# A change to a kernel

A Trainium2 kernel in raw Bass. Each change is traced through the code before it is run; then its result is given, and at the end why.

## The inputs

From the reference program:

~~~python
D_MODEL = 1024
BATCH = 1
SEQ = 512
DEPTH = 1
A_GROUPS = 4
A_GROUP_DIM = 128
A_WIDTH = A_GROUPS * A_GROUP_DIM
CHUNK = 128
N_HEADS = 4
HEAD_DIM = 128
B_WIDTH = N_HEADS * HEAD_DIM
KV_LATENT = 256
ROT_DIM = HEAD_DIM // 4
IDX_HEADS = 4
IDX_DIM = 64
IDX_ROT = IDX_DIM // 4
TOPK_MAX = 256
Q_BLOCK = 128
ROPE_THETA = 500000.0
N_BRANCHES = 2
PEER_HEADS = 8
PEER_KEY_DIM = 256
PEER_HALF = PEER_KEY_DIM // 2
N_KEYS = 128
N_EXPERTS = N_KEYS * N_KEYS
PEER_TOPK = 16
PEER_BLOCK = 128
EPS = 1e-6
SPLITS = (A_WIDTH, A_WIDTH, B_WIDTH, KV_LATENT, IDX_HEADS * IDX_DIM, IDX_DIM, IDX_HEADS, N_BRANCHES * D_MODEL)
IN_WIDTH = sum(SPLITS)
SPLIT_OFFSETS = tuple(int(o) for o in np.cumsum(SPLITS)[:-1])
D_MIX = D_MODEL
NEG = -1e30
FORCE = 1e6
F_FLOOR = 1e-30
NSA_HEADS = 8
NSA_KV_GROUPS = 2
NSA_HD = 64
CMP_LEN = 32
CMP_STRIDE = 16
CMP_HID = 256
SEL_BLOCK = 64
SEL_TOPK = 16
SEL_QBLOCK = 32
WINDOW = 512
WIN_QBLOCK = 128
HG_HEADS = 4
HG_DK = 128
HG_DV = 128
HG_CHUNK = 64
def setup_inputs(seed=0):
    out = dict(first_inputs(seed))
    for name, value in second_inputs(seed + 1).items():
        if name != "x":
            out[name + "_2"] = value
    return out
def setup_inputs(seed=0):
    import zlib
    import numpy as np
    out = dict(_drawn_inputs(seed))
    spreads = {}
    factors = {'norm1_g': 2.828,
     'v_norm_g': 7.087,
     'v_norm_b': 7.105,
     'kv_norm_g': 8.0,
     'q_norm_g': 8.0,
     'k_norm_g': 8.0,
     'norm2_g': 15.238,
     'ffn1_norm_2': 6.747,
     'mix_norm_2': 4.979,
     'cmp_pos_k_2': 200.0,
     'cmp_pos_v_2': 200.0,
     'hgrn_out_norm_2': 25.679,
     'ffn2_norm_2': 25.129,
     'final_norm_2': 21.615}
    for name, (base, spread) in spreads.items():
        noise = np.random.default_rng([zlib.crc32(name.encode()), seed]).standard_normal(out[name].shape)
        drawn = base * np.exp(spread * noise) if base else spread * noise
        out[name] = __import__('jax').numpy.asarray(drawn.astype(out[name].dtype))
    for name, factor in factors.items():
        out[name] = (out[name] * factor).astype(out[name].dtype)
    return out
~~~

## The kernel

This version passes the check below. Parts that the changes do not touch are left out, as marked.

~~~python
from contextlib import ExitStack
import concourse.bass as bass
from concourse import mybir
from concourse.alu_op_type import AluOpType as ALU
ACT = mybir.ActivationFunctionType
AX = mybir.AxisListType
F32 = mybir.dt.float32
F32R = mybir.dt.float32r
I32 = mybir.dt.int32
U32 = mybir.dt.uint32
P = 128
SEQ = 512
# ... lines 13 to 23 left out
    def sb(self, name, shape, dt=F32):
        return self.ctx.enter_context(self.nc.sbuf_tensor(name, shape, dt))
# ... lines 26 to 105 left out
def ffn_stage(nc, first, name, hT, x_hi, x_lo, up_w, down_w, norm_g, then_load=None, final=None):
    R = 3
    turn = first.loads
    n_up, n_hid = up_w.shape[0], up_w.shape[0] // 2
    n_all = n_up + n_hid
    with ExitStack() as ctx:
# ... lines 112 to 119 left out
        banks = [c.ps(f"{name}_bank{f}", [P, SEQ]) for f in range(KC)]
# ... lines 121 to 127 left out
        if final is not None:
# ... lines 129 to 133 left out
            sums, spread = banks[0][:, :TILES], banks[1]
            evicted, squared, summed, mean, root, inverse, spread_done, normed, stored, const = final_sems = [
# ... lines 136 to 154 left out
        with nc.Block() as block:
            @block.sync
            def _(sp):
# ... lines 158 to 167 left out
                if final is not None:
                    for f in range(KC):
                        sp.wait_ge(normed, f + 1)
# ... lines 171 to 181 left out
            def _(act):
# ... lines 183 to 193 left out
                for j in range(n_hid):
# ... lines 195 to 200 left out
                    act.copy(g_hi[:, j, :], prod[:, j % 2, :]).then_inc(hid_high, 1)
# ... lines 202 to 213 left out
            def _(dve):
# ... lines 215 to 255 left out
                if final is not None:
# ... lines 257 to 263 left out
                    for f in range(KC):
                        dve.scalar_tensor_tensor(hT[:, f, :], hT[:, f, :], last_gain[:, f:f + 1], spread[:],
                                                 ALU.mult, ALU.mult).then_inc(normed, 1)
# ... lines 267 to 323 left out
class PanelStream:
# ... lines 325 to 380 left out
    def high_part(self, act, g, k):
# ... lines 382 to 384 left out
        act.copy(self.hi[:, s, :], self.raw[s]).then_inc(self.high, 1)
# ... lines 386 to 392 left out
    def low(self, eng, g, k):
        s = k % RING
        eng.wait_ge(self.high, g * RING + (k + 1))
        eng.tensor_tensor(self.lo[:, s, :], self.raw[s], self.hi[:, s, :].bitcast(F32), ALU.subtract
                          ).then_inc(self.split, 1)
# ... lines 398 to 408 left out
class Attention:
    def __init__(self, c, name, units, ident, banks=2):
        self.units, self.ident, self.banks = units, ident, banks
# ... lines 412 to 422 left out
        (self.scored, self.maxed, self.shifted, self.exped, self.turned, self.copied, self.weighted,
         self.inverted, self.gated, self.stored) = self.sems = [
            c.sem(f"{name}_{x}") for x in ("scored", "maxed", "shifted", "exped", "turned", "copied",
                                           "weighted", "inverted", "gated", "stored")]
        self.gated_units = 0
    def vector(self, dve, beside=None):
        n = len(self.units)
        for i in range(n + 3):
            if i < n:
                u, w = self.units[i], self.units[i]["width"]
                dve.wait_ge(self.scored, i + 1)
                if i >= 2:
                    dve.wait_ge(self.exped, i - 1)
                dve.tensor_tensor_reduce(out=self.biased[:, i % 2, :w], in0=self.s_ps[i % 2][:, :w], in1=u["bias"],
                                         scale=1.0, scalar=-3.0e38, op0=ALU.add, op1=ALU.max,
                                         accum_out=self.top[:, i:i + 1]).then_inc(self.maxed, 1)
                dve.wait_ge(self.maxed, i + 1)
                dve.tensor_scalar(self.shift[:, i:i + 1], self.top[:, i:i + 1], -u["scale"], None, ALU.mult
                                  ).then_inc(self.shifted, 1)
            if beside is not None:
                beside(i)
            if i >= 3:
# ... lines 445 to 449 left out
                if u["gate"] is not None:
                    self.gated_units += 1
                    dve.tensor_tensor(inverse, inverse, u["gate"], ALU.mult).then_inc(self.gated, 1)
                    dve.wait_ge(self.gated, self.gated_units)
# ... lines 454 to 461 left out
    def scalar(self, act, beside=None):
        n = len(self.units)
        for i in range(n + 1):
            if i < n:
# ... lines 466 to 469 left out
                act.activation(self.probs[:, i % 2, :w], self.biased[:, i % 2, :w], ACT.Exp, scale=self.units[i]["scale"],
                               bias=self.shift[:, i:i + 1], accum_out=self.total[:, i:i + 1]
                               ).then_inc(self.exped, 1)
            if i >= 1:
# ... lines 474 to 477 left out
                act.copy(self.probsT[:, j % 2, :w], self.t_ps[j % self.banks][:, :w]).then_inc(self.copied, 1)
            if beside is not None:
                beside(i)
    def tensor(self, pe, beside=None, between=None):
        n = len(self.units)
        for i in range(n + 2):
            if i < n:
# ... lines 485 to 487 left out
                pe.matmul(self.s_ps[i % 2][:, :u["width"]], u["q"], u["k"], start=True, stop=True
                          ).then_inc(self.scored, 1)
            if between is not None:
                between(i)
            if 1 <= i <= n:
                j = i - 1
                pe.wait_ge(self.exped, j + 1)
                if j >= self.banks:
                    pe.wait_ge(self.copied, j - self.banks + 1)
# ... lines 497 to 502 left out
            if i >= 2:
                j = i - 2
                u = self.units[j]
                pe.wait_ge(self.copied, j + 1)
# ... lines 507 to 513 left out
def norm_and_project(nc, first, name, hT, x_hi, x_lo, gain, w, dst, plain, then_load=None, x_landed=None, ring=None,
# ... lines 515 to 517 left out
    turn = first.loads
    with ExitStack() as ctx:
# ... lines 520 to 537 left out
        def high_part(act, k):
            if k == 0:
                act.wait_ge(first.landed, 16 * turn)
# ... lines 541 to 544 left out
            act.copy(hi[k % R], raw_of(k)).then_inc(high, 1)
# ... lines 546 to 549 left out
        with nc.Block() as block:
# ... lines 551 to 568 left out
            def _(act):
# ... lines 570 to 583 left out
                for k in range(n):
                    if k + 5 < n:
                        high_part(act, k + 5)
                    if k < KC:
                        act.wait_ge(norm.xn_ready, k + 1)
                        act.copy(x_hi[:, k, :], norm.xn[:, k % 2, :]).then_inc(norm.x_high, 1)
# ... lines 590 to 594 left out
            def _(dve):
# ... lines 596 to 609 left out
                def x_low(kc):
                    dve.wait_ge(norm.x_high, kc + 1)
                    dve.tensor_tensor(x_lo[:, kc, :], norm.xn[:, kc % 2, :], x_hi[:, kc, :].bitcast(F32),
                                      ALU.subtract).then_inc(norm.x_split, 1)
# ... lines 614 to 643 left out
def project_onto(nc, first, name, x_hi, x_lo, w, hT, then_load):
    n, R, BANKS = w.shape[0], RING, 4
    turn = first.loads
    with ExitStack() as ctx:
# ... lines 648 to 656 left out
        with nc.Block() as block:
# ... lines 658 to 665 left out
            def _(act):
                for k in range(n):
                    if k == 0:
                        act.wait_ge(first.landed, 16 * turn)
# ... lines 670 to 673 left out
                    act.copy(hi[:, k % R, :], raw_of(k)).then_inc(high, 1)
# ... lines 675 to 699 left out
A_GROUPS = 4
# ... lines 701 to 703 left out
IDX_DIM = 64
TILES = SEQ // P
# ... lines 706 to 709 left out
U0, V0, Q0, C0, QI0, KI0, WI0 = 0, 4, 8, 12, 14, 16, 17
# ... lines 711 to 737 left out
class Gates:
    def __init__(self, c, first, w, x_hi, x_lo, out, result):
        self.first, self.turn = first, first.loads + 1
# ... lines 741 to 757 left out
    def high_part(self, act, k):
        if k == 0:
            act.wait_ge(self.first.landed, 16 * self.turn)
# ... lines 761 to 764 left out
        act.copy(self.hi[:, k % 2, :], self.raw_of(k)).then_inc(self.high, 1)
    def low(self, pool, k):
        pool.wait_ge(self.high, k + 1)
        pool.tensor_tensor(self.lo[:, k % 2, :], self.raw_of(k), self.hi[:, k % 2, :].bitcast(F32), ALU.subtract
                           ).then_inc(self.split, 1)
# ... lines 770 to 779 left out
    def evict(self, act, ps, stored, k):
# ... lines 781 to 783 left out
        act.copy(self.out[:, k % 2, :], ps[k % 2][:]).then_inc(self.evicted, 1)
# ... lines 785 to 787 left out
def prepare_and_select(nc, smalls, gs, gs_stored, proj, kT, vv, wi, ident, select, ya_hi, ya_lo):
    with ExitStack() as ctx:
# ... lines 790 to 796 left out
        cos = [c.sb(f"m1_cos{i}", [P, SEQ]) for i in range(2)]
        sq = c.sb("m1_sq", [P, 3 + N_HEADS, SEQ])
        ang = [sq[:, 2 + N_HEADS, :], c.sb("m1_ang", [P, SEQ])[:]]
        N_SUMS = TILES * (2 + N_HEADS)
        ms = c.sb("m1_ms", [P, N_SUMS])
        rstd = c.sb("m1_rstd", [P, N_SUMS])
        vn = c.sb("m1_vn", [P, TILES, SEQ])
        relu = vn
# ... lines 805 to 810 stand in the diff
        gs_ps = [c.ps(f"gs_ps{i}", [P, SEQ]) for i in range(2)]
# ... lines 812 to 818 stand in the diff
        JOBS = (["rot_qi0", "rot_qi1", "rot_ki", "wi"] + [f"logits{n}" for n in range(4)] + ["sums"]
# ... lines 820 to 826 stand in the diff
        N_FIRST = SUMS_OF["k"]
        def bank(x):
            return job_banks[NUM[x] % 2]
        with nc.Block() as block:
            @block.sync
            def _(sp):
                gs.load(sp, 2)
                gs.load(sp, 3)
                for k in range(gs.n):
                    gs.store(sp, gs_stored, k)
                    if k + 4 < gs.n:
                        gs.load(sp, k + 4)
            @block.gpsimd
            def _(pool):
                def causal(t):
                    pool.wait_ge(S["added"], IDX_HEADS * t)
                    diagonal = select[:, t, t * P:(t + 1) * P]
                    pool.affine_select(out=diagonal, in_=diagonal, compare_op=ALU.is_ge, fill=FUTURE, base=0,
                                       pattern=[[-1, P]], channel_multiplier=1).then_inc(S["causal"], 1)
                def gated_low(g):
                    pool.wait_ge(S["half"], g + 1)
                    pool.tensor_tensor(ya_lo[:, g, :], proj[:, U0 + g, :], ya_hi[:, g, :].bitcast(F32),
                                       ALU.subtract).then_inc(S["low"], 1)
# ... lines 850 to 853 left out
                                   pattern=[[-1, P]], channel_multiplier=1).then_inc(S["const"], 1)
                pool.wait_ge(small, smalls.count)
                pool.affine_select(out=wsT[:], in_=wsT[:], compare_op=ALU.is_ge, fill=0.0, base=0,
                                   pattern=[[0, A_GROUPS], [1, P]], channel_multiplier=-1
                                   ).then_inc(S["masked"], 1)
                pool.wait_ge(S["vt"], TILES)
                pool.memset(select[:, 0, :P], 0.0).then_inc(S["causal"], 1)
                pool.wait_ge(S["causal"], 1)
                pool.affine_select(out=select[:, 0, :P], in_=select[:, 0, :P], compare_op=ALU.is_ge, fill=MASKED,
                                   base=0, pattern=[[-1, P]], channel_multiplier=1).then_inc(S["causal"], 1)
                gs.low(pool, 2)
                causal(1)
                gs.low(pool, 3)
                causal(2)
                gs.low(pool, 4)
                causal(3)
# ... lines 870 to 877 stand in the diff
            @block.scalar
            def _(act):
                def evict_and_split(k):
                    gs.evict(act, gs_ps, gs_stored, k)
                    if k + 2 < gs.n:
                        gs.high_part(act, k + 2)
                def rectify(n):
                    w = (units[n][0] + 1) * P
                    act.wait_ge(job, NUM[f"logits{n}"] + 1)
                    if n >= 4:
                        act.wait_ge(S["added"], n - 3)
                    act.activation(relu[:, n % 4, :w], bank(f"logits{n}")[:, :w], ACT.Relu, scale=float(IDX_DIM) ** -0.5
                                   ).then_inc(S["relu"], 1)
                def square(i, tile):
                    act.activation(sq[:, i, :], tile, ACT.Square).then_inc(S["sq"], 1)
                def gated_high(g):
                    act.wait_ge(S["gated"], g + 1)
                    act.copy(ya_hi[:, g, :], proj[:, U0 + g, :]).then_inc(S["half"], 1)
                act.activation(proj[:, V0:V0 + 4, :], proj[:, V0:V0 + 4, :], ACT.Gelu_apprx_tanh
                               ).then_inc(S["gelu"], 1)
                for n, kind in enumerate((R64, R128)):
                    act.wait_ge(S["angle"], n + 1)
                    act.activation(sin[kind][:], ang[kind], ACT.Sin).then_inc(S["sines"], 1)
                    act.activation(cos[kind][:], ang[kind], ACT.Sin, scale=0.5).then_inc(S["sines"], 1)
                act.activation(proj[:, U0:U0 + 4, :], proj[:, U0:U0 + 4, :], ACT.Gelu_apprx_tanh
                               ).then_inc(S["gelu"], 1)
                evict_and_split(0)
                square(0, proj[:, C0, :])
                square(1, proj[:, C0 + 1, :])
                for h in range(N_HEADS):
                    square(2 + h, proj[:, Q0 + h, :])
                for n in range(4):
                    rectify(n)
                evict_and_split(1)
                act.wait_ge(S["ln_var"], 1)
                act.activation(sd[:], sd[:], ACT.Sqrt).then_inc(S["ln_sd"], 1)
                rectify(4)
                rectify(5)
                act.wait_ge(S["ms"], 1)
                act.activation(ms[:, :N_FIRST], ms[:, :N_FIRST], ACT.Sqrt).then_inc(S["root"], 1)
                evict_and_split(2)
                for n in range(6, 10):
                    rectify(n)
                evict_and_split(3)
# ... lines 922 to 939 stand in the diff
                evict_and_split(14)
                evict_and_split(15)
            @block.vector
            def _(dve):
                done, done_norms = [0], [0]
                def then(instruction):
                    done[0] += 1
                    instruction.then_inc(seq, 1)
                    dve.wait_ge(seq, done[0])
                def take(x):
                    dve.wait_ge(job, NUM[x] + 1)
                TWO_PI_1, TWO_PI_2 = 6.28125, 1.9353071795e-3
                ROUND = 12582912.0
                def angle(kind):
                    a = ang[kind]
                    then(dve.tensor_scalar(a, pos[:], inv[:, kind:kind + 1], None, ALU.mult))
                    then(dve.tensor_scalar(turns[:], a, 1.0 / (2 * 3.141592653589793), ROUND, ALU.mult, ALU.add))
                    then(dve.tensor_scalar(turns[:], turns[:], -ROUND, None, ALU.add))
                    then(dve.scalar_tensor_tensor(a, turns[:], -TWO_PI_1, a, ALU.mult, ALU.add))
                    then(dve.scalar_tensor_tensor(a, turns[:], -TWO_PI_2, a, ALU.mult, ALU.add))
                    dve.tensor_scalar(a, a, 3.1415925, -3.1415925, ALU.min, ALU.max).then_inc(S["angle"], 1)
                def cosine(n, kind):
                    dve.wait_ge(S["sines"], 2 * n + 2)
                    then(dve.tensor_tensor(cos[kind][:], cos[kind][:], cos[kind][:], ALU.mult))
                    then(dve.tensor_scalar(cos[kind][:], cos[kind][:], -2.0, 1.0, ALU.mult, ALU.add))
                def normed(x, tile, gain):
                    take(f"rstd_{x}")
                    dve.scalar_tensor_tensor(tile, tile, gain, bank(f"rstd_{x}")[:], ALU.mult, ALU.mult
                                             ).then_inc(S["normed"], 1)
                    done_norms[0] += 1
                    dve.wait_ge(S["normed"], done_norms[0])
                    dve.sem_inc(took, 1)
                def rope(x, tile, kind):
                    take(x)
                    then(dve.tensor_tensor(tile, tile, cos[kind][:], ALU.mult))
                    dve.tensor_tensor(turned[:], bank(x)[:], sin[kind][:], ALU.mult).then_inc(took, 1)
                    dve.wait_ge(took, TOOK[x])
                    then(dve.tensor_tensor(tile, tile, turned[:], ALU.add))
                def score(n):
                    t, h = units[n]
                    w = (t + 1) * P
                    dve.wait_ge(S["relu"], n + 1)
                    if h == 0:
                        dve.tensor_scalar(select[:, t, :w], relu[:, n % 4, :w], wi[:, t, h:h + 1], None, ALU.mult
                                          ).then_inc(S["added"], 1)
                    else:
                        dve.wait_ge(S["added"], n)
                        dve.scalar_tensor_tensor(select[:, t, :w], relu[:, n % 4, :w], wi[:, t, h:h + 1],
                                                 select[:, t, :w], ALU.mult, ALU.add).then_inc(S["added"], 1)
                def search(t, rounds):
                    w = (t + 1) * P
                    for _ in range(rounds):
                        then(dve.max(best[:], select[:, t, :w]))
                        then(dve.match_replace(select[:, t, :w], best[:], select[:, t, :w], TAKEN))
                def found(t):
                    w = (t + 1) * P
# ... lines 996 to 1003 stand in the diff
                    dve.wait_ge(S["z"], g + 1)
                    dve.tensor_tensor(proj[:, U0 + g, :], proj[:, U0 + g, :], banks[g][:], ALU.mult
                                      ).then_inc(S["gated"], 1)
                dve.wait_ge(smalls.positions, 32)
                then(dve.tensor_copy(pos[:], posi[:]))
                angle(R64)
                angle(R128)
                cosine(0, R64)
                rope("rot_qi0", proj[:, QI0, :], R64)
                rope("rot_qi1", proj[:, QI0 + 1, :], R64)
                rope("rot_ki", proj[:, KI0, :], R64)
                take("wi")
                dve.tensor_scalar(wi[:], bank("wi")[:].rearrange("p (t n) -> p t n", t=TILES)[:, :, 0:IDX_HEADS],
                                  float(IDX_HEADS) ** -0.5, None, ALU.mult).then_inc(took, 1)
                dve.wait_ge(took, TOOK["wi"])
                for t in range(TILES):
                    dve.wait_ge(S["vt"], t + 1)
                    then(dve.bn_stats(stats[:, t, :], banks[t][:]))
                    then(dve.bn_aggr(mv[:, t, :], stats[:, t, :]))
                dve.tensor_scalar(sd[:], mv[:, :, 1], EPS, None, ALU.add).then_inc(S["ln_var"], 1)
                cosine(1, R128)
# ... lines 1025 to 1027 left out
                dve.wait_ge(S["causal"], 2 + 1)
                search(1, 8)
                take("sums")
                dve.tensor_scalar(ms[:, :TILES], bank("sums")[:, :TILES], 1.0 / KV_LATENT, EPS, ALU.mult, ALU.add
                                  ).then_inc(seq, 1)
                done[0] += 1
                dve.tensor_scalar(ms[:, TILES:N_FIRST], bank("sums")[:, TILES:N_FIRST], 1.0 / P, EPS, ALU.mult, ALU.add
                                  ).then_inc(S["ms"], 1)
                dve.wait_ge(seq, done[0])
                dve.wait_ge(S["ms"], 1)
                dve.sem_inc(took, 1)
                for n in range(4, 8):
                    score(n)
# ... lines 1041 to 1046 stand in the diff
                dve.wait_ge(S["root"], 1)
                dve.reciprocal(rstd[:, :N_FIRST], ms[:, :N_FIRST]).then_inc(S["rstd"], 1)
                found(1)
                dve.wait_ge(S["causal"], 2 + 2)
                search(2, 2)
                take("rstd_c")
                for k in range(2):
                    last = dve.scalar_tensor_tensor(proj[:, C0 + k, :], proj[:, C0 + k, :], gains[:, k:k + 1],
                                                    bank("rstd_c")[:], ALU.mult, ALU.mult)
                last.then_inc(S["normed"], 1)
                done_norms[0] += 1
                dve.wait_ge(S["normed"], done_norms[0])
                dve.sem_inc(took, 1)
                search(2, 2)
# ... lines 1061 to 1077 stand in the diff
                                  ).then_inc(S["ms"], 1)
                dve.wait_ge(S["ms"], 2)
                dve.sem_inc(took, 1)
                dve.wait_ge(S["causal"], 2 + 3)
                search(3, 1)
                dve.wait_ge(S["root"], 2)
                dve.reciprocal(rstd[:, N_FIRST:], ms[:, N_FIRST:]).then_inc(S["rstd"], 1)
# ... lines 1085 to 1111 stand in the diff
                at = [0]
                def parts(count):
                    for _ in range(count):
                        gs.part(pe, gs_ps, at[0] // KC, at[0] % KC)
                        at[0] += 1
                def start(x):
                    if NUM[x] >= 2:
# ... lines 1119 to 1124 stand in the diff
                    instruction.then_inc(job, 1)
                def sums(out, squares):
                    for t in range(TILES):
                        for i, n in enumerate(squares):
                            last = pe.matmul(out[:, t:t + 1], sq[:, n, t * P:(t + 1) * P], ones[:, 0:1],
                                             start=i == 0, stop=i == len(squares) - 1)
                    return last
                def spread(x):
                    start(f"rstd_{x}")
                    for t in range(TILES):
                        first = SUMS_OF[x] + t
                        last = pe.matmul(bank(f"rstd_{x}")[:, t * P:(t + 1) * P],
                                         rstd[:, first:first + 1].broadcast_to([P, P]), ident[:], start=True, stop=True)
                    finish(last)
                def turn(x, kind, tile):
                    start(x)
                    finish(pe.matmul(bank(x)[:], rot[:, kind, :], tile, start=True, stop=True))
                def logits(n):
                    t, h = units[n]
                    x = f"logits{n}"
                    start(x)
                    half = slice(IDX_DIM * (h % 2), IDX_DIM * (h % 2 + 1))
                    finish(pe.matmul(bank(x)[:, :(t + 1) * P], proj[half, QI0 + h // 2, t * P:(t + 1) * P],
                                     proj[half, KI0, :(t + 1) * P], start=True, stop=True))
                def gating(g):
                    pe.matmul(banks[g][:], ones[0:1, :], bs[:, g, :].unsqueeze(1).broadcast_to([1, TILES, P]),
                              start=True, stop=False, skip_group_check=True)
                    for t in range(TILES):
                        last = pe.matmul(banks[g][:, t * P:(t + 1) * P], vn[:, t, g * P:(g + 1) * P], wsT[:, g, :],
                                         start=False, stop=t == TILES - 1, skip_group_check=True)
                    last.then_inc(S["z"], 1)
                pe.wait_ge(small, smalls.count)
                turn("rot_qi0", R64, proj[:, QI0, :])
                turn("rot_qi1", R64, proj[:, QI0 + 1, :])
                parts(3)
                pe.wait_ge(S["const"], 3)
                pe.wait_ge(S["gelu"], 1)
                for t in range(TILES):
                    for f in range(4):
# ... lines 1164 to 1186 stand in the diff
                    logits(n)
# ... lines 1188 to 1243 stand in the diff
def turn_to_features(nc, name, tok, n, hi, lo, ident):
    with ExitStack() as ctx:
        c = Chip(nc, ctx)
        banks = [c.ps(f"{name}_bank{i}", [P, SEQ]) for i in range(4)]
        turned, high, low = (c.sem(f"{name}_{x}") for x in ("turned", "high", "low"))
        with nc.Block() as block:
            @block.tensor
            def _(pe):
                for f in range(n):
                    if f >= 4:
                        pe.wait_ge(low, f - 3)
                    for t in range(TILES):
                        last = pe.transpose(banks[f % 4][:, t * P:(t + 1) * P], tok[:, t, f * P:(f + 1) * P],
# ... lines 1257 to 1259 left out
            def _(act):
                for f in range(n):
                    act.wait_ge(turned, f + 1)
                    act.copy(hi[:, f, :], banks[f % 4][:]).then_inc(high, 1)
            @block.vector
            def _(dve):
                for f in range(n):
                    dve.wait_ge(high, f + 1)
                    dve.tensor_tensor(lo[:, f, :], banks[f % 4][:], hi[:, f, :].bitcast(F32), ALU.subtract
                                      ).then_inc(low, 1)
    clear_semaphores(nc, [turned, high, low])
# ... lines 1271 to 1289 left out
def merge_branches(nc, first, w, gates, then_load, ya_hi, ya_lo, yb_hi, yb_lo, m_hi, m_lo):
    with ExitStack() as ctx:
        c = Chip(nc, ctx)
        R = 3
        turn = first.loads
# ... lines 1295 to 1302 left out
        S = {x: c.sem(f"mg_{x}") for x in ("high", "split", "product", "gated", "a", "b", "merged", "m_high", "m_split")}
        def raw_of(n):
            return raw[:, n % R, :] if n else first.raw[:]
        with nc.Block() as block:
# ... lines 1307 to 1319 left out
            def _(act):
                def high(n):
                    if n == 0:
                        act.wait_ge(first.landed, 16 * turn)
# ... lines 1324 to 1327 left out
                    act.copy(hi[:, n % R, :], raw_of(n)).then_inc(S["high"], 1)
                def gated(n):
                    act.wait_ge(gate_landed[n % R], 16 * (n // R + 1))
                    act.activation(gate[:, n % R], gate[:, n % R], ACT.Sigmoid).then_inc(S["gated"], 1)
# ... lines 1332 to 1334 left out
                for n in range(KC):
# ... lines 1336 to 1340 left out
                    act.copy(m_hi[:, n, :], m[:, n % 2, :]).then_inc(S["m_high"], 1)
# ... lines 1342 to 1348 left out
            def _(dve):
                for n in range(KC):
                    now = gate[:, n % R]
                    dve.wait_ge(S["product"], n + 1)
                    dve.wait_ge(S["gated"], n + 1)
# ... lines 1354 to 1377 left out
def first_mixer(nc, first, gains, x_landed, hT, x_hi, x_lo, d):
    with ExitStack() as ctx:
        c = Chip(nc, ctx)
        ya_hi, ya_lo, yb_hi, yb_lo = (c.sb(x, [P, 4, SEQ], F32R) for x in ("ya_hi", "ya_lo", "yb_hi", "yb_lo"))
        with ExitStack() as inner:
# ... lines 1383 to 1386 left out
            kT = c.sb("m1_kT", [P, SEQ])
            vv = c.sb("m1_vv", [P, TILES, P])
# ... lines 1389 to 1393 left out
            with ExitStack() as preparing:
                gs = Gates(Chip(nc, preparing), first, d["w_gates"], x_hi, x_lo, gs_out, d["gates"])
# ... lines 1396 to 1403 left out
                clear_semaphores(nc, gs.sems)
            def wait_gates_and_load(sp):
                for s in range(2):
                    sp.wait_ge(gs_stored[s], 16 * gs.n // 2)
                first.load(sp, d["w_merge"][0])
            attend_selected(nc, proj, kT, vv, select, ident, yb_hi, yb_lo, wait_gates_and_load)
# ... lines 1410 to 1414 left out
PEER_HEADS = 8
N_KEYS = 128
PEER_TOPK = 16
# ... lines 1418 to 1420 left out
def route_tokens(nc, stream, units, qT, keys, keys_landed, iota, packed, chosen, parted):
    with ExitStack() as ctx:
# ... lines 1423 to 1433 left out
        half = c.sb("rt_half", [P, 2, PEER_HEADS, PEER_TOPK], U32)
# ... lines 1435 to 1441 left out
        banks = [c.ps(f"rt_bank{i}", [P, SEQ]) for i in range(4)]
# ... lines 1443 to 1446 left out
        S = {x: c.sem(f"rt_{x}") for x in ("const", "scored", "copied", "searched", "seq", "shifted",
                                           "exped", "resulted", "turned", "stored", "listed")}
        with nc.Block() as block:
# ... lines 1450 to 1468 left out
            def _(pe):
                pe.wait_ge(keys_landed, 16)
                pe.wait_ge(S["const"], 2)
                def turn(t):
                    pe.wait_ge(S["resulted"], t + 1)
                    if t >= 1:
                        pe.wait_ge(S["stored"], t)
                    for i in range(3):
                        last = pe.transpose(out_ps[:, i * P:(i + 1) * P],
                                            result[:, i].rearrange("p h k -> p (h k)"), ident[:])
                    last.then_inc(S["turned"], 1)
                def score(t):
                    for i in range(HALVES):
                        if i % 4 == 0 and t >= 1:
                            pe.wait_ge(S["copied"], 4 * (t - 1) + i // 4 + 1)
                        last = pe.matmul(banks[i // 4][:, (i % 4) * P:(i % 4 + 1) * P],
                                         qT[:, i, t * P:(t + 1) * P], keys[:, i, :], start=True, stop=True)
                        if i % 4 == 3:
                            last.then_inc(S["scored"], 1)
# ... lines 1488 to 1499 left out
            def _(act):
                def copy_scores(t):
                    for b in range(4):
                        act.wait_ge(S["scored"], 4 * t + b + 1)
                        if t >= 2:
                            act.wait_ge(S["searched"], t - 1)
                        act.copy(sub[:, t % 2, 4 * b:4 * b + 4, :].rearrange("p i n -> p (i n)"), banks[b][:]
                                 ).then_inc(S["copied"], 1)
# ... lines 1508 to 1528 left out
            def _(dve):
# ... lines 1530 to 1563 left out
                for t in range(TILES):
                    dve.wait_ge(S["copied"], 4 * t + 4)
# ... lines 1566 to 1600 left out
def build_routing(nc, stream, done, iota, packed, routing, load_ahead):
# ... lines 1602 to 1608 left out
    with ExitStack() as ctx:
# ... lines 1610 to 1614 left out
        banks = [c.ps(f"br_bank{i}", [P, 4, N_KEYS]) for i in range(4)]
        stream.take_banks(c, "bs")
        S = {x: c.sem(f"br_{x}") for x in ("picked", "hots", "product", "taken", "stored0", "stored1")}
# ... lines 1618 to 1701 left out
def combine_experts(nc, stream, ahead, hT, hidden, routing, chosen, parted, table, gathered, down_w, then_load):
    J = RING
    n_panels = hidden.shape[0]
    pairs_of = n_panels // (2 * J)
    with ExitStack() as ctx:
# ... lines 1707 to 1727 left out
        with nc.Block() as block:
# ... lines 1729 to 1733 left out
            def _(sp):
                def body(p, n, i):
                    j, half = i % J, i // J
                    if j == 0:
                        sp.wait_ge(prod_done, n + J)
                        sp.dma_start(route[:, half], routing_of(routing, n, J)).then_inc(r_landed[half], 16)
# ... lines 1740 to 1753 left out
            def _(act):
                def body(p, n, i):
# ... lines 1756 to 1758 left out
                    act.copy(b_hi[:, j, :], b_raw[j]).then_inc(b_high, 1)
                    act.wait_ge(prod_done, n + 1 + 2 * J)
                    act.copy(g_hi[:, j, :], prod[:, i % 2, :]).then_inc(hid_high, 1)
                pairs(act, body)
            @block.vector
            def _(dve):
# ... lines 1765 to 1768 left out
                def body(p, n, i):
                    j, half = i % J, i // J
                    dve.wait_ge(h_landed[j], p * 32 + 16 * (half + 1))
                    if j == 0:
                        dve.wait_ge(r_landed[half], p * 16 + 16)
# ... lines 1774 to 1798 left out
                added = 0
# ... lines 1800 to 1914 left out
NSA_HD = 64
# ... lines 1916 to 1931 left out
def project_and_compress(nc, first, gain, hT, x_hi, x_lo, d, proj, hg, f, qp, rstd, vsel, vwin, gates, o_tok, ident, far):
    scale = float(NSA_HD) ** -0.5
# ... lines 1934 to 1947 left out
    with ExitStack() as ctx:
# ... lines 1949 to 1974 left out
        S = {x: c.sem(f"cp_{x}") for x in (
            "high", "split", "product", "taken", "plain_high", "plain_split",
            "w", "hturned", "hidden", "const", "scaling", "biases", "turned", "copied", "gates", "gated", "blocks",
            "part_used", "hid", "gelu", "kc", "kcopied", "scored", "seq", "shifted", "exped", "weights", "pturned", "pcopied",
            "out", "stored", "lb", "lb_shift", "lb_exp", "sig", "nsig", "silu", "f", "key", "query")}
# ... lines 1980 to 1989 left out
        def bank(k):
            return (*panel_ps, *turn_ps, pT_ps[0])[k] if k < EARLY else panel_ps[k % 3]
# ... lines 1992 to 1995 left out
        with nc.Block() as block:
# ... lines 1997 to 2045 left out
            def _(pe):
# ... lines 2047 to 2057 left out
                def turn(t):
                    if t == 0:
                        pe.wait_ge(S["const"], 4)
                        pe.wait_ge(S["taken"], 5)
                    if t >= 2:
                        pe.wait_ge(S["copied"], t - 1)
                    for i, tile in enumerate((VSEL, VWIN, GL)):
                        last = pe.transpose(turn_ps[t % 2][:, i * P:(i + 1) * P], proj[:, tile, t * P:(t + 1) * P],
                                            ident[:])
                    last.then_inc(S["turned"], 1)
# ... lines 2068 to 2209 left out
            def _(dve):
                done = [0]
                def then(instruction):
                    done[0] += 1
                    instruction.then_inc(S["seq"], 1)
                    dve.wait_ge(S["seq"], done[0])
# ... lines 2216 to 2224 left out
                def take(k):
                    dve.wait_ge(S["product"], k + 1)
                    if NQ0 <= (NSA_ORDER[k] if k < n_nsa else -1) < NQ0 + 4:
                        r = NSA_ORDER[k] - NQ0
                        dve.scalar_tensor_tensor(place_of(k), bank(k)[:], qscale[:, r:r + 1], rstd[:], ALU.mult, ALU.mult
                                                 ).then_inc(S["taken"], 1)
                    else:
                        dve.tensor_tensor(place_of(k), bank(k)[:], rstd[:], ALU.mult).then_inc(S["taken"], 1)
# ... lines 2233 to 2285 left out
                        dve.tensor_copy(vwin[:, t, :], turn_ps[t % 2][:, P:2 * P]).then_inc(S["copied"], 1)
# ... lines 2287 to 2355 left out
def attend_and_recur(nc, att, c, w_hg, then_load, proj, hg, f, qp, rstd, ident, out_norm, o_tok, x_hi, x_lo):
# ... lines 2357 to 2378 left out
    S = {x: c.sem(f"hg_{x}") for x in (
        "high", "split", "product", "taken", "gate", "gain", "zeros", "masks", "v_turned", "v_copied", "paired", "same", "scored", "doubled", "keys_doubled", "masked",
        "k_turned", "k_copied", "added", "state", "whole", "squared", "mean", "root", "inverse", "normed",
        "y_turned", "y", "y_high", "y_low", "o_turned", "o_high", "o_low")}
# ... lines 2383 to 2391 left out
    BANK_OF_K, BANK_OF_WRITE, BANK_OF_TILE, BANK_OF_O = (0, 1, 0), (0, 1, 1), (1, 0, 0, 1), (0, 1, 0, 1)
# ... lines 2393 to 2400 left out
    def halves(x, size, e):
        half = x.shape[1] // 2
# ... lines 2403 to 2405 left out
    with nc.Block() as block:
# ... lines 2407 to 2415 left out
        def _(pool):
# ... lines 2417 to 2428 left out
            def double_keys(m, e):
# ... lines 2430 to 2434 left out
                half = total.shape[1] // 2
# ... lines 2436 to 2451 left out
        def _(pe):
# ... lines 2453 to 2523 left out
            def whole_tile(t):
                bank = ps[BANK_OF_TILE[t]]
# ... lines 2526 to 2579 left out
        def _(act):
            def square(t):
                act.wait_ge(S["whole"], t + 1)
                bank = ps[BANK_OF_TILE[t]]
# ... lines 2584 to 2624 left out
        def _(dve):
            def take(k):
                dve.wait_ge(S["product"], k + 1)
                dve.tensor_tensor(hg[:, HG_LAST[k], :], panel_ps[:], rstd[:], ALU.mult).then_inc(S["taken"], 1)
# ... lines 2629 to 2633 left out
            def double(m, e):
# ... lines 2635 to 2638 left out
                half = total.shape[1] // 2
# ... lines 2640 to 2656 left out
            def step(t):
                dve.wait_ge(S["added"], t + 1)
                bank = ps[BANK_OF_WRITE[t]]
# ... lines 2660 to 2675 left out
            def gated(t):
# ... lines 2677 to 2722 left out
def second_mixer(nc, first, gains, hT, x_hi, x_lo, d):
    with ExitStack() as ctx:
# ... lines 2725 to 2727 left out
        proj = c.sb("n_proj", [P, N_PROJ2, SEQ])
# ... lines 2729 to 2735 left out
        def unit(t, h, branch):
# ... lines 2737 to 2739 left out
            return dict(q=proj[part, NQ0 + h % 4, t * P:(t + 1) * P], k=proj[part, keys, :w], width=w,
                        bias=far[:, at:at + w], v=lambda b: values[:, b, part], dv=NSA_HD, add=True,
# ... lines 2742 to 2749 left out
def build_program(nc, a, out):
    with ExitStack() as ctx:
# ... lines 2752 to 2756 left out
        a["gates"] = nc.dram_tensor("gates", [2 * KC, P, SEQ], F32).ap()
# ... lines 2758 to 2788 left out
    for kind, half, heads in ((0, 16, (0,)), (1, 8, (0, 64))):
# ... lines 2790 to 2843 left out
def kernel(**inputs):
# ... lines 2845 to 2849 left out
    for name, value in laid_out(inputs).items():
        value = np.ascontiguousarray(value)
# ... lines 2852 to 2858 left out
~~~

## The check

Each version is built for the chip and then run in the instruction-level simulator with its race detector on. The run must end, and the outputs must be finite and agree with the reference within bounds. A version can fail by a data race, a semaphore race, a deadlock, NaN or inf, wrong values, a read of memory that it has not written, or a refusal by the build. The simulator fills memory that was never written with NaN and refuses most reads of bytes that still belong to an earlier tile.

## Change 1, to the kernel above

~~~diff
--- before.py
+++ after.py
@@ -805,6 +805,7 @@
         stats = c.sb("m1_stats", [P, TILES, 6])
         mv = c.sb("m1_mv", [P, TILES, 2])
         sd = c.sb("m1_sd", [P, TILES])
+        off = c.sb("m1_off", [P, TILES])
         best = c.sb("m1_best", [P, 8])
         turned = c.sb("m1_turned", [P, SEQ])
         banks = [c.ps(f"m1_bank{i}", [P, SEQ]) for i in range(4)]
@@ -812,7 +813,7 @@
         job_banks = [c.ps(f"m1_job{i}", [P, SEQ]) for i in range(2)]
         S = {x: c.sem(f"m1_{x}") for x in (
             "const", "masked", "gelu", "vt", "ln_var", "ln_sd", "vnorm", "seq", "sq", "job", "took", "ms", "root", "rstd",
-            "half", "angle", "sines", "normed", "gated", "low", "z", "relu", "added", "causal", "scored")}
+            "half", "angle", "sines", "normed", "off", "centred", "gated", "low", "z", "relu", "added", "causal", "scored", "copied")}
         small, job, took, seq = smalls.landed, S["job"], S["took"], S["seq"]
         R128, R64 = 0, 1
         units = [(t, h) for t in range(1, TILES) for h in range(IDX_HEADS)]
@@ -820,7 +821,7 @@
                 + [f"logits{n}" for n in range(4, 12)]
                 + ["rstd_c", "rstd_q0", "rstd_q1", "k", "rstd_q2", "vv", "rstd_q3", "sum_k",
                    "rot_q0", "rstd_k", "rot_q1", "rot_q2", "rot_k", "rot_q3"])
-        TAKEN_BY_DVE = [x for x in JOBS if "logits" not in x]
+        TAKEN_BY_DVE = [x for x in JOBS if "logits" not in x and x not in ("k", "vv")]
         NUM = {x: i for i, x in enumerate(JOBS)}
         TOOK = {x: i + 1 for i, x in enumerate(TAKEN_BY_DVE)}
         SUMS_OF = {"c": 0, **{f"q{h}": TILES * (1 + h) for h in range(N_HEADS)}, "k": TILES * (1 + N_HEADS)}
@@ -870,8 +871,8 @@
                 for k in range(5, 14):
                     gs.low(pool, k)
                 gated_low(0)
+                gated_low(1)
                 gs.low(pool, 14)
-                gated_low(1)
                 gs.low(pool, 15)
                 gated_low(2)
                 gated_low(3)
@@ -922,18 +923,27 @@
                 rectify(10)
                 rectify(11)
                 evict_and_split(4)
+                act.wait_ge(S["off"], 1)
+                act.wait_ge(S["added"], 12)
+                for t in range(TILES):
+                    act.activation(vn[:, t, :], banks[t][:], ACT.Identity, bias=off[:, t:t + 1], scale=sd[:, t:t + 1]
+                                   ).then_inc(S["centred"], 1)
                 evict_and_split(5)
-                act.wait_ge(took, TOOK["k"])
+                act.wait_ge(job, NUM["k"] + 1)
+                act.copy(kT[:], bank("k")[:]).then_inc(S["copied"], 1)
+                act.wait_ge(S["copied"], 1)
                 square(2 + N_HEADS, kT[:])
                 evict_and_split(6)
+                act.wait_ge(job, NUM["vv"] + 1)
+                act.copy(vv[:].rearrange("p t n -> p (t n)"), bank("vv")[:]).then_inc(S["copied"], 1)
                 evict_and_split(7)
                 act.wait_ge(S["ms"], 2)
                 act.activation(ms[:, N_FIRST:], ms[:, N_FIRST:], ACT.Sqrt).then_inc(S["root"], 1)
                 for k in range(8, 12):
                     evict_and_split(k)
                 gated_high(0)
+                gated_high(1)
                 evict_and_split(12)
-                gated_high(1)
                 evict_and_split(13)
                 gated_high(2)
                 gated_high(3)
@@ -996,8 +1006,7 @@
                     dve.tensor_scalar(select[:, t, :w], select[:, t, :w], (TAKEN + FUTURE) / 2, MASKED, ALU.is_gt,
                                       ALU.mult).then_inc(S["scored"], 1)
                 def value(t):
-                    then(dve.tensor_scalar(vn[:, t, :], banks[t][:], mv[:, t, 0:1], sd[:, t:t + 1], ALU.subtract,
-                                           ALU.mult))
+                    dve.wait_ge(S["centred"], t + 1)
                     then(dve.tensor_tensor(vn[:, t, :], vn[:, t, :], vg[:], ALU.mult))
                     dve.tensor_tensor(vn[:, t, :], vn[:, t, :], vb[:], ALU.add).then_inc(S["vnorm"], 1)
                 def gated(g):
@@ -1041,6 +1050,7 @@
                     search(1, 1)
                 dve.wait_ge(S["ln_sd"], 1)
                 then(dve.reciprocal(sd[:], sd[:]))
+                dve.scalar_tensor_tensor(off[:], mv[:, :, 0], -1.0, sd[:], ALU.mult, ALU.mult).then_inc(S["off"], 1)
                 for n in range(8, 12):
                     score(n)
                     search(1, 1)
@@ -1061,17 +1071,11 @@
                 normed("q0", proj[:, Q0, :], gains[:, 2:3])
                 search(2, 2)
                 normed("q1", proj[:, Q0 + 1, :], gains[:, 2:3])
-                search(2, 2)
-                take("k")
-                dve.tensor_copy(kT[:], bank("k")[:]).then_inc(took, 1)
-                search(2, 2)
+                search(2, 3)
                 normed("q2", proj[:, Q0 + 2, :], gains[:, 2:3])
-                search(2, 2)
-                take("vv")
-                dve.tensor_copy(vv[:].rearrange("p t n -> p (t n)"), bank("vv")[:]).then_inc(took, 1)
-                search(2, 2)
+                search(2, 3)
                 normed("q3", proj[:, Q0 + 3, :], gains[:, 2:3])
-                search(2, 2)
+                search(2, 4)
                 found(2)
                 take("sum_k")
                 dve.tensor_scalar(ms[:, N_FIRST:], bank("sum_k")[:, :TILES], 1.0 / P, EPS, ALU.mult, ALU.add
@@ -1085,27 +1089,27 @@
                 rope("rot_q0", proj[:, Q0, :], R128)
                 value(0)
                 search(3, 1)
-                value(1)
-                search(3, 2)
-                value(2)
                 normed("k", kT[:], gains[:, 3:4])
                 search(3, 1)
-                value(3)
                 rope("rot_q1", proj[:, Q0 + 1, :], R128)
+                value(1)
                 search(3, 1)
                 rope("rot_q2", proj[:, Q0 + 2, :], R128)
+                value(2)
                 search(3, 1)
                 rope("rot_k", kT[:], R128)
+                value(3)
+                search(3, 1)
+                rope("rot_q3", proj[:, Q0 + 3, :], R128)
                 search(3, 2)
                 gated(0)
-                search(3, 1)
+                search(3, 2)
                 gated(1)
-                rope("rot_q3", proj[:, Q0 + 3, :], R128)
                 search(3, 2)
                 gated(2)
-                search(3, 1)
+                search(3, 2)
                 gated(3)
-                search(3, 3)
+                search(3, 2)
                 found(3)
             @block.tensor
             def _(pe):
@@ -1119,6 +1123,8 @@
                         previous = JOBS[NUM[x] - 2]
                         if "logits" in previous:
                             pe.wait_ge(S["relu"], int(previous[6:]) + 1)
+                        elif previous in ("k", "vv"):
+                            pe.wait_ge(S["copied"], 1 if previous == "k" else 2)
                         else:
                             pe.wait_ge(took, TOOK[previous])
                 def finish(instruction):
@@ -1164,23 +1170,23 @@
                         last = pe.transpose(banks[t][:, f * P:(f + 1) * P], proj[:, V0 + f, t * P:(t + 1) * P],
                                             ident[:])
                     last.then_inc(S["vt"], 1)
-                parts(5)
+                parts(6)
                 turn("rot_ki", R64, proj[:, KI0, :])
                 parts(1)
                 start("wi")
                 for t in range(TILES):
                     last = pe.transpose(bank("wi")[:, t * P:(t + 1) * P], proj[:, WI0, t * P:(t + 1) * P], ident[:])
                 finish(last)
-                parts(3)
+                parts(5)
                 pe.wait_ge(took, TOOK["wi"])
                 for n in range(4):
                     logits(n)
-                    parts(1)
+                    parts(2)
                 start("sums")
                 pe.wait_ge(S["sq"], 2 + N_HEADS)
                 sums(bank("sums")[:, :TILES], (0, 1))
                 for h in range(N_HEADS):
-                    parts(1)
+                    parts(2)
                     last = sums(bank("sums")[:, TILES * (1 + h):TILES * (2 + h)], (2 + h,))
                 finish(last)
                 for n in range(4, 12):
@@ -1188,56 +1194,56 @@
                     parts(2)
                 pe.wait_ge(S["rstd"], 1)
                 spread("c")
+                parts(2)
+                spread("q0")
                 parts(3)
-                spread("q0")
-                parts(4)
                 spread("q1")
-                parts(4)
+                parts(3)
                 pe.wait_ge(S["normed"], 1)
                 start("k")
                 for k in range(2):
                     last = pe.matmul(bank("k")[:], wuk[:, k, :], proj[:, C0 + k, :], start=k == 0, stop=k == 1)
                 finish(last)
-                parts(5)
+                parts(3)
                 spread("q2")
-                parts(5)
+                parts(3)
                 start("vv")
                 for t in range(TILES):
                     for k in range(2):
                         last = pe.matmul(bank("vv")[:, t * P:(t + 1) * P], proj[:, C0 + k, t * P:(t + 1) * P],
                                          wuv[:, k, :], start=k == 0, stop=k == 1)
                 finish(last)
-                parts(5)
+                parts(3)
                 spread("q3")
-                parts(5)
+                parts(3)
                 start("sum_k")
                 pe.wait_ge(S["sq"], 3 + N_HEADS)
                 finish(sums(bank("sum_k"), (2 + N_HEADS,)))
-                parts(3)
+                parts(2)
                 pe.wait_ge(S["normed"], 2)
                 turn("rot_q0", R128, proj[:, Q0, :])
                 parts(4)
                 pe.wait_ge(S["rstd"], 2)
                 spread("k")
-                parts(4)
+                parts(5)
                 pe.wait_ge(S["normed"], 2 + N_HEADS - 1)
                 turn("rot_q1", R128, proj[:, Q0 + 1, :])
-                parts(4)
+                parts(6)
                 turn("rot_q2", R128, proj[:, Q0 + 2, :])
-                parts(4)
+                parts(6)
                 pe.wait_ge(S["normed"], 2 + N_HEADS)
                 turn("rot_k", R128, kT[:])
-                parts(4)
+                parts(6)
+                turn("rot_q3", R128, proj[:, Q0 + 3, :])
+                parts(5)
                 pe.wait_ge(S["masked"], 1)
                 pe.wait_ge(S["vnorm"], TILES)
                 gating(0)
-                parts(4)
+                parts(5)
                 gating(1)
-                parts(4)
-                turn("rot_q3", R128, proj[:, Q0 + 3, :])
-                parts(4)
+                parts(5)
                 gating(2)
-                parts(4)
+                parts(5)
                 gating(3)
                 parts(gs.n * KC - at[0])
     clear_semaphores(nc, [*S.values(), smalls.landed, smalls.positions])
~~~

### Trace

1. The hunks in order.
   - `m1_off` [P, 4] fp32 is added in SBUF.
   - Semaphores `off`, `centred` and `copied` join `S`.
   - "k" and "vv" leave `TAKEN_BY_DVE`, which renumbers `TOOK`.
   - On Pool, `gated_low(1)` moves before `gs.low(pool, 14)`.
   - On ScalarE, four Identity activations go from `banks[t]` to `vn`. The `kT` and `vv` copies from `bank("k")` and `bank("vv")` move here, and `gated_high(1)` moves before `evict_and_split(12)`.
   - On VectorE, `value` waits on `centred`, `off` is computed, the two copies go, and the searches, values, ropes and gated calls are reordered.
   - On TensorE, `start` gets a branch for "k"/"vv". Every `parts(...)` count is redistributed, and `rot_q3` moves before `gating(0)`.

2. Are the new operands legal and written? `off` is written by `dve.scalar_tensor_tensor(off[:], mv[:, :, 0], -1.0, sd[:], ...)`, after `then(dve.reciprocal(sd[:], sd[:]))` has waited on `seq`. ScalarE waits `S["off"]` >= 1 before it reads `off` and `sd`. The Trainium skill's ScalarE page gives ACTIVATE per-partition [128,1] scale and bias operands, and ScalarE may read PSUM. The value x·sd − mean·sd is the old (x − mean)·sd. This closes.

3. `relu = vn`: can ScalarE overwrite scores that are still being read? There are 3·4 = 12 units, and the last read of `relu` increments `added` to 12. ScalarE waits `act.wait_ge(S["added"], 12)` before writing `vn`. VectorE computes `off` before `score(8)`, and `rectify(10)` and `rectify(11)` precede the ScalarE wait, so that wait makes no circle of its own.

4. Is the PSUM side of `banks[t]` ordered? VectorE's `bn_stats` reads precede `off`, the ScalarE reads follow it, and `value(t)` waits `centred` t+1. TensorE's gating waits `vnorm` 4, so the banks are free by then.

5. Job numbers: the rot_qi0, rot_qi1, rot_ki and wi jobs are 0..3, logits0..3 are 4..7, sums is 8, logits4..11 are 9..16, rstd_c is 17, rstd_q0 is 18, rstd_q1 is 19, k is 20, rstd_q2 is 21, vv is 22, rstd_q3 is 23, sum_k is 24, and the rest follow to rot_q3 at 30. `start("vv")` waits `copied` 1, and `start("sum_k")` waits `copied` 2; both share bank 0 with their predecessor. VectorE's new take order (c, q0, q1, q2, q3, sum_k, rot_q0, k, rot_q1, rot_q2, rot_k, rot_q3) agrees with `TOOK` 6..17. `copied` is incremented only by ScalarE, in order, with a wait between the two. `square(2 + N_HEADS, kT[:])` waits `copied` 1. Closed.

6. The `parts` counts remain. `gs.part(pe, gs_ps, at[0] // KC, at[0] % KC)` has KC = 1024/128 = 8, so panel k begins at part 8k, and 16 panels make 128 parts. The body of `part` is left out, but `self.hi` and `self.lo` have two slots (`k % 2`), and panel k's slots are filled by `high_part(k)`, called in `evict_and_split(k - 2)`, and by `gs.low(pool, k)`. `gs_ps[k % 2]` is also emptied by `evict(k - 2)`. Panel k therefore cannot correctly start before those.

7. The running count on TensorE is as follows.
   - `parts(3)` gives 3, `parts(6)` gives 9, `parts(1)` gives 10, and `parts(5)` gives 15.
   - The loop over logits 0..3 with `parts(2)` gives 23.
   - The loop in sums, four of `parts(2)`, gives 31.
   - In the loop over n = 4..11, the first trip issues `logits(4)`, then parts 31 and 32.

8. Part 16 (panel 2) falls after `logits(0)`. It needs `evict_and_split(0)`, which precedes the squares and every `rectify`, and `gs.low(pool, 2)`, which waits only on `vt` and earlier things. Parts 0..7 are already issued. Fine.

9. Part 24 (panel 3) falls in the sums loop at h = 0 (parts 23 and 24). It needs `evict_and_split(1)`, after `rectify(0..3)`, whose logits are all issued, and `gs.low(pool, 3)`, after `causal(1)`, which waits `added` 4. Units 0..3 have their logits, so this can be met. Lines 1025 to 1027 are left out, but the four scores belong to that place, since `causal` 3 follows.

10. Part 32 (panel 4, kc 0) falls right after `logits(4)`. Who supplies it? `high_part(4)` and the eviction of panel 2 are both in `evict_and_split(2)`. ScalarE's order before it is `rectify(4)`, `rectify(5)`, `act.wait_ge(S["ms"], 1)`, the Sqrt, then `evict_and_split(2)`. `rectify(5)` begins with `act.wait_ge(job, NUM["logits5"] + 1)`, that is job >= 11. After `logits(4)`, job is 10. `logits(5)` is the next trip on TensorE, behind part 32. TensorE waits for ScalarE and ScalarE waits for TensorE: a cycle.

11. Does another path free it? The Pool path closes the same circle a second time: `gs.low(pool, 4)` stands behind `causal(2)`, which waits `added` 8, that is scores up to unit 7 and hence logits 7, also behind part 32. In the old code the counts were 3+5+1+3+4+4 = 20, so part 32 came after `logits(10)`, when both conditions had been met. The old split had slack there that the new one spends. TensorE matmuls run in program order by the Trainium skill's TensorE page, so `logits(5)` cannot slip ahead of part 32.

12. Later places, briefly. Before `gating(1)` 106 parts are issued, under panel 14's start at 112, so the moved `gated_high(1)` and `gated_low(1)` before panel 14 close no circle. `rot_q3` precedes `gating(0)` on both engines.

13. Weighing: the new data paths are ordered. The redistributed parts put panel 4's first product ahead of `logits(5)`, while its operands need `rectify(5)` and the score of unit 7. If the unseen `part` waits for its operands, as two-slot buffers demand, the run stops on every schedule. Only a `part` without that wait would show a race instead, which is unlikely. The forecast is a deadlock.

Verdict before the run: it deadlocks (chance of passing: 4 in 100).

### Result

The version deadlocked.

~~~text
DeadlockException: Deadlock detected!
simulate(): machine quiescent with 5 timeline(s) still parked — deadlock:
  Core 0: PL waits for DVE, DVE waits for ACT, ACT waits for PE, PE waits for PL.
  The program has branches, so an instruction said to be still to come may never run.
  Core 0: PL is stuck at I-994 (RegisterMove, just before kernel.py:845): m1_added (Sem167) is 5 and must be >= 8. DVE I-1334 (TensorScalarPtr, kernel.py:997) would add 1, but comes 1 instruction after I-1333, where DVE is stuck; 6 more instructions would add to it.
  Core 0: DVE is stuck at I-1333 (EventSemaphore, just before kernel.py:997): m1_relu (Sem166) is 5 and must be >= 6. ACT I-1072 (Activation, kernel.py:890) would add 1, but comes 1 instruction after I-1071, where ACT is stuck; 6 more instructions would add to it.
  Core 0: ACT is stuck at I-1071 (EventSemaphore, just before kernel.py:890): m1_job (Sem152) is 10 and must be >= 11. PE I-1784 (Matmult, kernel.py:1153) would add 1, but comes 4 instructions after I-1779, where PE is stuck; 20 more instructions would add to it.
  Core 0: PE is stuck at I-1779 (EventSemaphore, just before kernel.py:37): gs_split (Sem118) is 4 and must be >= 5. PL I-996 (TensorTensor, kernel.py:768) would add 1, but comes 2 instructions after I-994, where PL is stuck; 11 more instructions would add to it.
  Core 0: SP is stuck at I-920 (DMACopy, kernel.py:787): gs_evicted (Sem120) is 2 and must be >= 3. ACT I-1077 (TensorCopy, kernel.py:784) would add 1, but comes 4 instructions after I-1071, where ACT is stuck; 13 more instructions would add to it.
~~~

## Trying a fix

Steps 10 and 11 found it: PE's `gs_split` 4 of 5 is panel 4's product, ACT's `m1_job` 10 of 11 is `rectify(5)`, PL's `m1_added` 5 of 8 is `causal(2)`. Part 40 likewise precedes `logits(11)`. At most 32 parts may precede `logits(7)`, and 40 `logits(11)`.

~~~diff
--- before.py
+++ after.py
@@ -1178,5 +1178,5 @@
                     last = pe.transpose(bank("wi")[:, t * P:(t + 1) * P], proj[:, WI0, t * P:(t + 1) * P], ident[:])
                 finish(last)
-                parts(5)
+                parts(3)
                 pe.wait_ge(took, TOOK["wi"])
                 for n in range(4):
@@ -1187,5 +1187,5 @@
                 sums(bank("sums")[:, :TILES], (0, 1))
                 for h in range(N_HEADS):
-                    parts(2)
+                    parts(1)
                     last = sums(bank("sums")[:, TILES * (1 + h):TILES * (2 + h)], (2 + h,))
                 finish(last)
~~~

The count is 25 before `logits(4)`, 31 before `logits(7)` and 39 before `logits(11)`, so panels 4 and 5 start behind the logits they need. Fewer early parts could starve evictions, but 55 before `start("vv")`, 61 before `start("sum_k")` and 67 before `spread("k")` exceed the needed 48, 56 and 64. The left-out body of `part` and a hidden race remain the risk; a pass is likely. Chance of passing: 88 in 100.

The patched version passed the check.

The pass bears the cause out, and the patch cures it; the patched version was not run on a chip. It defers six early parts, giving up that share of the interleaving. Neither hunk ran alone; by count, either leaves 27 or 29 parts before `logits(4)`, over the 26 that fit. Alternatively, preparing panels 4 and 5 earlier on Pool and ScalarE could keep the counts.

## Why change 1 failed

The rule comes from code and message: a wait never met stops everything behind it on that engine, so a panel's first part may stand only behind the jobs that its operands wait for. Before the change 20 parts preceded `logits(4)`, so panel 4 opened after `logits(10)`. A chip would hang too, since the Trainium skill's page on debugging hangs names unsatisfiable semaphore waits as a cause.

The trace in hindsight. The forecast of the change was right. Steps 7, 10 and 11 decided it. The message names step 11's circle; step 10's is real in the printed code but is not the one listed.

Step 1 is false in "Every `parts(...)` count is redistributed": among others the first `parts(3)`, the `parts(1)` after `rot_ki`, the `parts(2)` in the loop over logits 4 to 11 and the `parts(4)` after `rot_q0` are unchanged, and step 7 counts with the right values. No step looks at panel 5, whose circle lay behind the one that stopped the run; the try found it, and the patched version keeps clear of it.

Step 8 is false in "waits only on `vt` and earlier things": `low` itself runs `pool.wait_ge(self.high, k + 1)`, here `high` >= 3. The same step's `evict_and_split(0)` supplies it, so its conclusion holds.

Step 6 and the weighing rested on the unprinted body of `part`; the message settles that doubt, since PE is stuck waiting for `gs_split`. Step 9 leaned on the left-out scores of units 0 to 3; `added` at 5 shows they ran.

To carry over. When interleaved matmul counts are redistributed on one engine, find after which job each panel's first part now falls, and check that the calls preparing that panel on the other engines do not stand behind waits for a later job.
